# A change to a kernel

A Trainium2 kernel in Tile. Each change is traced through the code before it is run; then its result is given, and at the end why.

## The inputs

From the reference program:

~~~python
D_MODEL = 1024
BATCH = 1
SEQ = 1024
DEPTH = 1
MIX_WIDTH = D_MODEL
DIFF_WIDTH = MIX_WIDTH // 2
RET_WIDTH = MIX_WIDTH - DIFF_WIDTH
N_DIFF_HEADS = 4
DIFF_V_DIM = DIFF_WIDTH // N_DIFF_HEADS
DIFF_QK_DIM = DIFF_V_DIM // 2
N_RET_HEADS = 4
RET_V_DIM = RET_WIDTH // N_RET_HEADS
RET_QK_DIM = RET_V_DIM // 2
DIFF_QK_COLS = N_DIFF_HEADS * 2 * DIFF_QK_DIM
RET_QK_COLS = N_RET_HEADS * RET_QK_DIM
SPLIT_SIZES = (DIFF_QK_COLS, DIFF_QK_COLS, DIFF_WIDTH, RET_QK_COLS, RET_QK_COLS, RET_WIDTH, RET_WIDTH)
SPLIT_POINTS = (512, 1024, 1536, 1792, 2048, 2560)
IN_COLS = 3072
ROPE_THETA = 500000.0
ROPE_FRACTION = 4
RET_THETA = 10000.0
Q_BLOCK = 128
RET_CHUNK = 128
N_KEYS = 128
N_EXPERTS = N_KEYS * N_KEYS
PEER_HEADS = 8
PEER_TOPK = 16
PEER_KEY_DIM = 256
PEER_TOKEN_BLOCK = 128
EPS = 1e-6
kernel_name = 'hybrid_diffattn_retnet_peer_encoder'
_drawn_inputs = setup_inputs
def setup_inputs(seed: int = 0) -> dict:
    key = jax.random.key(seed)
    ks = jax.random.split(key, 16)
    f32 = jnp.float32
    nrm = jax.random.normal
    x = nrm(ks[0], (BATCH, SEQ, D_MODEL), f32)
    attn_norm_g = 1.0 + 0.02 * nrm(ks[1], (DEPTH, D_MODEL), f32)
    w_in = nrm(ks[2], (DEPTH, D_MODEL, IN_COLS), f32) * D_MODEL ** -0.5
    diff_lambda = 0.1 * nrm(ks[3], (DEPTH, 4, DIFF_QK_DIM), f32)
    diff_norm_g = 1.0 + 0.02 * nrm(ks[4], (DEPTH, DIFF_V_DIM), f32)
    gammas = 1.0 - jnp.exp2(-5.0 - jnp.arange(N_RET_HEADS, dtype=f32))
    base = jnp.log(-jnp.log(gammas))
    ret_log_decay = base[None, None, :] + 0.05 * nrm(ks[5], (DEPTH, 2, N_RET_HEADS), f32)
    ret_norm_g = 1.0 + 0.02 * nrm(ks[6], (DEPTH, N_RET_HEADS, RET_V_DIM), f32)
    w_out = nrm(ks[7], (DEPTH, MIX_WIDTH, D_MODEL), f32) * MIX_WIDTH ** -0.5
    ffn_norm_g = 1.0 + 0.02 * nrm(ks[8], (DEPTH, D_MODEL), f32)
    peer_w_query = nrm(ks[9], (DEPTH, D_MODEL, PEER_HEADS * PEER_KEY_DIM), f32) * D_MODEL ** -0.5
    peer_sub_keys = nrm(ks[10], (DEPTH, PEER_HEADS, 2, N_KEYS, PEER_KEY_DIM // 2), f32) * (PEER_KEY_DIM // 2) ** -0.5
    peer_u = nrm(ks[11], (DEPTH, N_EXPERTS, D_MODEL), f32) * D_MODEL ** -0.5
    peer_v = nrm(ks[12], (DEPTH, N_EXPERTS, D_MODEL), f32) * PEER_HEADS ** -0.5
    final_norm_g = 1.0 + 0.02 * nrm(ks[13], (D_MODEL,), f32)
    return {'x': x, 'attn_norm_g': attn_norm_g, 'w_in': w_in, 'diff_lambda': diff_lambda,
            'diff_norm_g': diff_norm_g, 'ret_log_decay': ret_log_decay, 'ret_norm_g': ret_norm_g,
            'w_out': w_out, 'ffn_norm_g': ffn_norm_g, 'peer_w_query': peer_w_query,
            'peer_sub_keys': peer_sub_keys, 'peer_u': peer_u, 'peer_v': peer_v,
            'final_norm_g': final_norm_g}
def setup_inputs(seed=0):
    import zlib
    import numpy as np
    out = dict(_drawn_inputs(seed))
    spreads = {}
    factors = {'diff_lambda': 5.582,
     'diff_norm_g': 10.19,
     'ret_norm_g': 11.058,
     'ffn_norm_g': 7.558,
     'final_norm_g': 20.765}
    for name, (base, spread) in spreads.items():
        noise = np.random.default_rng([zlib.crc32(name.encode()), seed]).standard_normal(out[name].shape)
        drawn = base * np.exp(spread * noise) if base else spread * noise
        out[name] = __import__('jax').numpy.asarray(drawn.astype(out[name].dtype))
    for name, factor in factors.items():
        out[name] = (out[name] * factor).astype(out[name].dtype)
    return out
~~~

## The kernel

This version passes the check below. Parts that the changes do not touch are left out, as marked.

~~~python
import math
from contextlib import ExitStack
import numpy as np
import concourse.bass as bass
import concourse.tile as tile
from concourse import mybir
from concourse.masks import make_identity
F32 = mybir.dt.float32
F32R = mybir.dt.float32r
I32 = mybir.dt.int32
BF16 = mybir.dt.bfloat16
U32 = mybir.dt.uint32
# ... lines 13 to 15 left out
PSUM = bass.MemoryType.PSUM
DRAM = bass.MemoryType.DRAM
P = 128
D = 1024
T = 1024
NT = T // P
DC = D // P
EPS = 1e-6
LAMBDA_INIT = 0.8 - 0.6 * math.exp(-0.3 * 0)
HP = 16
# ... lines 26 to 32 stand in the diff
EARLY = 1.0
# ... lines 34 to 40 stand in the diff
    nc = tc.nc
    V, S, G, PE = nc.vector, nc.scalar, nc.gpsimd, nc.tensor
    dbg = dbg or {}
    def bc(a, shape):
        return a.to_broadcast(shape)
    def split(hi, lo, src, scale=None):
        if scale is None:
            S.activation(hi, src, AF.Copy)
            V.tensor_tensor(lo, src, hi.bitcast(F32), op=ALU.subtract)
        else:
            S.activation(hi, src, AF.Copy, scale=scale)
            V.scalar_tensor_tensor(lo, src, scale, hi.bitcast(F32), op0=ALU.mult, op1=ALU.subtract)
    def mm3(out, ah, al, bh, bl, first, last):
        PE.matmul(out, ah, bh, start=first, stop=False)
        PE.matmul(out, ah, bl, start=False, stop=False)
        PE.matmul(out, al, bh, start=False, stop=last)
    with ExitStack() as top:
        const = top.enter_context(tc.tile_pool(name="const", bufs=1))
        dram = top.enter_context(tc.tile_pool(name="dram", bufs=1, space=DRAM))
        ident = const.tile([P, P], F32, name="ident")
# ... lines 61 to 67 left out
        v_dr = dram.tile([T, 2, 512], F32, name="v_dr")
        x1_dr = [dram.tile([P, D], F32, name=f"x1_dr{t}") for t in range(NT)]
        xn_dr = [dram.tile([P, D], F32, name=f"xn_dr{t}") for t in range(NT)]
        mixp = ExitStack()
        mx = mixp.enter_context(tc.tile_pool(name="mx", bufs=1))
        mixr = mx.tile([P, NT, 512], F32, name="mixr")
        kq = {}
        def load_k(h):
            kt = pk.tile([P, 2, 2, T], F32R, name="kt")
            qt = [pk.tile([P, 2, 512], F32R, name=f"qt{g}") for g in range(2)]
            k_dr = qk_dr["dk"][h].rearrange("s (m d) t -> d m s t", m=2)
            for u in range(2):
                s = slice(64 * u, 64 * u + 64)
                for m in range(2):
                    G.dma_start(kt[s, m], k_dr[:, m])
            kq[h] = kt, qt
        def load_q(h, g):
            q_dr = qk_dr["dq"][h].rearrange("s (m d) t -> s d m t", m=2)
            for u in range(2):
                s = slice(64 * u, 64 * u + 64)
                G.dma_start(kq[h][1][g][s], q_dr[u][:, :, g * 512:g * 512 + 512])
        with ExitStack() as es:
            rps = ExitStack()
            rp = rps.enter_context(tc.tile_pool(name="rp", bufs=1, side="right"))
            pa = es.enter_context(tc.tile_pool(name="pa", bufs=1))
            pw = es.enter_context(tc.tile_pool(name="pw", bufs=2))
            ps = es.enter_context(tc.tile_pool(name="pm", bufs=1, space=PSUM))
# ... lines 95 to 102 left out
            def consts():
                for n_, w in (("cos_r", 64), ("sin_r", 64), ("cos_d", 16), ("sin_d", 16)):
                    tabs[n_] = pa.tile([P, NT, w], F32, name=n_)
# ... lines 106 to 130 left out
            ones = pa.tile([P, 1], F32, name="ones")
# ... lines 132 to 137 left out
            def rope(t, x, n, half, nm):
# ... lines 139 to 141 left out
                t1 = pw.tile([P, n, w], F32, name="t1" + nm)
                t2 = pw.tile([P, n, w], F32, name="t2" + nm)
# ... lines 144 to 146 left out
                G.tensor_tensor(t2[:, :, half:w], g[:, :, 0:half],
                                bc(sin[:, t, None, half:w], [P, n, half]), op=ALU.mult)
                V.tensor_tensor(g[:, :, 0:w], t1, t2, op=ALU.add)
            def evac(nm, t, o):
                r = rsx[:, t:t + 1]
                if nm == "rqk":
                    S.activation(rqk[t][:, 0:256], o[:, 0:256], AF.Copy, scale=r)
                    S.activation(rqk[t][:, 256:512], o[:, 256:512], AF.Copy, scale=rsx8[:, t:t + 1])
                    rope(t, rqk[t], 8, 32, "r")
                elif nm == "rv":
                    S.activation(rv[t], o, AF.Copy, scale=r)
                elif nm == "rg":
                    S.activation(mixr[:, t], o, AF.Silu, scale=r)
                elif nm == "dv":
                    vs = pw.tile([P, 2, 512], F32R, name="vs")
                    split(vs[:, 0], vs[:, 1], o, r)
                    nc.sync.dma_start(v_dr[t * P:(t + 1) * P], vs.bitcast(F32))
                else:
                    qn = pw.tile([P, 512], F32, name="qn")
                    S.activation(qn, o, AF.Copy, scale=rsx8[:, t:t + 1] if nm == "dq" else r)
                    rope(t, qn, 8, 8, "d")
                    return qn
                return None
            def heads(nm, t, qn):
                p = ps.tile([P, 4, P], F32, name="tp")
                for h in range(4):
                    PE.transpose(p[:, h, :], qn[:, h * P:(h + 1) * P], ident)
                qs = pw.tile([P, 4, 2, P], F32R, name="qs")
                split(qs[:, :, 0], qs[:, :, 1], p)
                nc.sync.dma_start(qk_dr[nm].rearrange("h s p t -> p (h s) t")[:, :, t * P:(t + 1) * P],
                                  qs.rearrange("p h s t -> p (h s) t").bitcast(F32))
            st = [rp.tile([P, 4, P], F32, name=f"st{c}") for c in range(NT)]
            def retention():
# ... lines 180 to 182 left out
                for c in range(NT):
                    kd = pw.tile([P, 4, 2, 64], F32, name="kd")
# ... lines 185 to 204 left out
                for c in range(NT):
# ... lines 206 to 229 left out
                    po = ps.tile([P, 4, P], F32, name="ro")
# ... lines 231 to 236 left out
                    ce = pw.tile([P, 4, P], F32, name="ce")
                    V.tensor_tensor(ce, po, bc(mu[:, :, None], [P, 4, P]), op=ALU.subtract)
                    sq = pw.tile([P, 4, P], F32, name="sq", bufs=1)
                    S.activation(sq, ce, AF.Square)
                    sv = pw.tile([P, 4], F32, name="sv")
                    V.reduce_sum(sv, sq, axis=AX.X)
                    rs = pw.tile([P, 4], F32, name="rs")
                    tm = pw.tile([P, 4], F32, name="tm")
                    rsqrt(rs, sv, P, tm)
                    yield
                    sg = mixr[:, c]
                    V.tensor_tensor(ce, ce, bc(rs[:, :, None], [P, 4, P]), op=ALU.mult)
                    G.tensor_tensor(sg, sg, ret_g, op=ALU.mult)
                    G.tensor_tensor(sg, sg, ce.rearrange("p h d -> p (h d)"), op=ALU.mult)
            xs = {}
            def load_x(half, squares):
                xs["h"], xs["l"] = [], []
                for c in range(DC):
                    xr = pw.tile([P, 512], F32, name="xr")
                    nc.sync.dma_start(xr, ap["xT"][c * P:(c + 1) * P, half * 512:half * 512 + 512])
                    xh = pa.tile([P, 512], F32R, name=f"xh{c}", tag=f"xh{c}")
# ... lines 258 to 273 stand in the diff
            for gi, (half, nm) in enumerate(order):
                squares = ps.tile([P, 4, P], F32, name="ro") if gi in (0, 3) else None
                xg = iter(()) if half == at_half else load_x(half, squares)
                at_half = half
                os = [ps.tile([P, 512], F32, name="om", bufs=4) for _ in range(4)]
                for c2 in range(DC // 2):
                    for _ in range(2):
                        next(xg, None)
                    wr = pw.tile([P, 2, 512], F32, name="wr")
                    nc.sync.dma_start(wr, ap["w_in"][gidx[nm], c2])
                    wh = pw.tile([P, 2, 512], F32R, name="wh", bufs=4)
                    wl = pw.tile([P, 2, 512], F32R, name="wl", bufs=4)
                    split(wh, wl, wr)
                    ks = [(k, tt) for k in range(2) for tt in range(4)]
                    if c2 == DC // 2 - 1:
                        ks = [(k, tt) for tt in range(4) for k in range(2)]
# ... lines 290 to 304 left out
                if gi == 10:
                    for _ in ret:
                        pass
                    rps.close()
                    kqs = ExitStack()
                    pk = kqs.enter_context(tc.tile_pool(name="kq", bufs=2, side="right"))
                    load_k(0)
                    load_q(0, 0)
                for tt in range(4):
                    t = 4 * half + tt
                    qn = evac(nm, t, os[tt])
                    if qn is not None:
                        late.append((nm, t, qn))
# ... lines 318 to 337 stand in the diff
            l4 = lamt.rearrange("p (a b) d -> p a b d", b=2)
            V.tensor_tensor(lpr, l4[:, :, 0, :], l4[:, :, 1, :], op=ALU.mult)
            le = pc.tile([P, 2], F32, name="le")
            V.reduce_sum(le, lpr, axis=AX.X)
            S.activation(le, le, AF.Exp)
            nlam = pc.tile([P, 1], F32, name="nlam")
            V.tensor_tensor(nlam, le[:, 1:2], le[:, 0:1], op=ALU.subtract)
            V.tensor_scalar_add(nlam, nlam, -LAMBDA_INIT)
            dg = pc.tile([P, P], F32, name="dg")
            S.dma_start(dg, bc(ap["diff_g"], [P, P]))
            V.tensor_scalar_mul(dg, dg, 1.0 - LAMBDA_INIT)
            ah = [pc.tile([P, 4, 512], F32R, name=f"ah{k}", tag=f"ah{k}") for k in range(2)]
            al = [pc.tile([P, 4, 512], F32R, name=f"al{k}", tag=f"al{k}") for k in range(2)]
            vts, rc = {}, {}
            def load_v(h):
                vts[h] = pw.tile([P, 2, NT, P], F32R, name="vt")
                for u in range(2):
                    G.dma_start(vts[h][:, u],
                                      v_dr.rearrange("(t p) s c -> p s t c", p=P)[:, u, :, h * P:(h + 1) * P])
            def scores(h, g, t, between=None):
                kt, qt = kq[h][0], kq[h][1][g]
                tk = slice(t * P, t * P + P)
                if t == 0:
# ... lines 361 to 367 stand in the diff
                            PE.matmul(pq[:, ks], qt[:, m, tk], kt[:, m, r, ks], start=r == 0, stop=r == 1)
                    mxv = pw.tile([P, 1], F32, name="mxv", bufs=6)
                    V.tensor_reduce(mxv, pq, AX.X, ALU.max, negate=True)
                    em = pe.tile([P, T], F32, name="em")
                    se = pw.tile([P, 1], F32, name="se", bufs=6)
                    S.activation(em, pq, AF.Exp, bias=mxv, accum_out=se)
                    e.append(em)
                    sm.append(se)
                    if between is not None:
                        next(between, None)
                return e, sm
            def combine(h, g, t, e, sm):
                cf = pw.tile([P, 1], F32, name="cf", bufs=4)
                V.reciprocal(rc[h, g][:, t:t + 1], sm[0])
                V.reciprocal(cf, sm[1])
                V.scalar_tensor_tensor(cf, cf, sm[0], nlam, op0=ALU.mult, op1=ALU.mult)
                if t % 2:
                    V.scalar_tensor_tensor(e[0], e[1], cf, e[0], op0=ALU.mult, op1=ALU.add)
                else:
                    S.activation(e[1], e[1], AF.Copy, scale=cf)
                    G.tensor_tensor(e[0], e[0], e[1], op=ALU.add)
                return e[0]
# ... lines 390 to 396 stand in the diff
            def values(h, out):
                vt = vts[h]
                po = ps.tile([P, 512], F32, name="avp", bufs=1)
                for j in range(NT):
                    mm3(po, vt[:, 0, j], vt[:, 1, j], ah[j // 4][:, j % 4], al[j // 4][:, j % 4],
                        j == 0, j == NT - 1)
                    if j == 3:
                        yield
                oT = pw.tile([P, 512], F32, name="oT", bufs=1)
                S.activation(oT, po, AF.Copy)
                out.append(oT)
            def norm(h, g, oT):
                p = ps.tile([P, 4, P], F32, name="avp", bufs=1)
                for t in range(4):
                    PE.transpose(p[:, t, :], oT[:, t * P:t * P + P], ident)
                at = pw.tile([P, 4, P], F32, name="at", bufs=1)
                V.tensor_tensor(at, p, bc(rc[h, g][:, :, None], [P, 4, P]), op=ALU.mult)
                sq = pw.tile([P, 4, P], F32, name="asq", bufs=1)
                S.activation(sq, at, AF.Square)
                sv = pw.tile([P, 4], F32, name="asv")
                V.reduce_sum(sv, sq, axis=AX.X)
                rs = pw.tile([P, 4], F32, name="ars")
                tm = pw.tile([P, 4], F32, name="atm")
                rsqrt(rs, sv, P, tm)
# ... lines 421 to 434 stand in the diff
                    vg = values(done[0], oT)
                if u + 2 < len(units):
                    sc[u + 2] = scores(*units[u + 2], vg)
                if vg is not None:
                    for _ in vg:
                        pass
                if 0 <= u < len(units):
                    h, g, t = units[u]
                    if g == 0 and t == 1 and h < 3:
                        load_k(h + 1)
# ... lines 445 to 456 stand in the diff
                nc.sync.dma_start(dbg["mix"][t * P:(t + 1) * P, 0:512], mixa[:, t])
                nc.sync.dma_start(dbg["mix"][t * P:(t + 1) * P, 512:1024], mixr[:, t])
        nB = len(SETS["B"])
        wB = nB * P
        px = top.enter_context(tc.tile_pool(name="px", bufs=1, side="right"))
# ... lines 462 to 467 stand in the diff
        def turned(ps, nm, i, xn, tag):
            hs = slice(i * P, i * P + P)
            for k in range(2):
                p = ps.tile([P, 4, P], F32, name=tag)
                for j in range(4):
                    PE.transpose(p[:, j, :], xn[:, (4 * k + j) * P:(4 * k + j + 1) * P], ident)
                split(nT[nm][0][:, 4 * k:4 * k + 4, hs], nT[nm][1][:, 4 * k:4 * k + 4, hs], p)
        w = (nB + 1) // 2 * P
        SEGS = [[("B", 0, w)], [("B", w, wB), ("A0", 0, P)]]
        def query(pool, ps, segs, wh, wl, tag, aside):
            n = sum(e - b for seg in segs for _, b, e in seg)
# ... lines 479 to 481 left out
            for seg in segs:
                w = sum(e - b for _, b, e in seg)
                pq = ps.tile([P, w], F32, name=tag[0], bufs=tag[1])
                o = 0
                for nm, b, e in seg:
                    for c in range(DC):
                        mm3(pq[:, o:o + e - b], wh[:, c], wl[:, c], nT[nm][0][:, c, b:e], nT[nm][1][:, c, b:e],
                            c == 0, c == DC - 1)
                    o += e - b
                if aside:
                    q = pool.tile([P, w], F32, name="pqr")
                    S.activation(q, pq, AF.Copy)
                    S.activation(qh[:, at:at + w], pq, AF.Copy)
                    G.tensor_tensor(ql[:, at:at + w], q, qh[:, at:at + w].bitcast(F32), op=ALU.subtract)
                else:
# ... lines 497 to 551 stand in the diff
                    nc.sync.dma_start(xn_dr[t], xn)
                if "x1" in dbg:
# ... lines 554 to 584 stand in the diff
            return pool.tile([P, n, 8, TOPK], F32, name=f"sel{k}")
        def chosen(sel, i, j):
            ei, ej = [o[:, i].rearrange("p h k -> p (h k)") for o in sel[:2]]
            V.scalar_tensor_tensor(idx[:, j], ei, float(P), ej, op0=ALU.mult, op1=ALU.add)
        def experts(sel, n, segs, pq_, pw, ps, wb, tags, bufs, first=None):
            iot = pw.tile([P, TOPK, TOPK], BF16, name="iot", bufs=1)
            G.iota(iot, pattern=[[1, TOPK], [0, TOPK]], base=0, channel_multiplier=0,
                   allow_small_or_imprecise_dtypes=True)
            def top16(vals, idxs, s, n, nm):
                V.max(vals[:, 0:8], s)
                V.max_index(idxs[:, 0:8], vals[:, 0:8], s)
# ... lines 596 to 606 stand in the diff
                return cs
            def choose(h, cs, ti):
                tif = pw.tile([P, n, 2, TOPK], BF16, name="tif")
                V.tensor_copy(tif.rearrange("p n a k -> p (n a k)"), ti.rearrange("p n a k -> p (n a k)"))
                bv = pw.tile([P, n, TOPK], F32, name="bv")
# ... lines 612 to 617 stand in the diff
                ex = pw.tile([P, n, TOPK], F32, name="ex")
                V.tensor_scalar(f(ex), f(bp), 72.0, 0.0, op0=ALU.subtract, op1=ALU.max)
                tw = pw.tile([P, n, TOPK], F32, name="tw")
                V.tensor_scalar(f(tw), f(r8), 1.0, 0.0, op0=ALU.subtract, op1=ALU.max)
                row = pw.tile([P, n, TOPK], BF16, name="row")
                V.tensor_tensor(f(row), f(tw), f(ex), op=ALU.add)
                tc_ = pw.tile([P, n, TOPK], F32, name="tc_")
                V.scalar_tensor_tensor(f(tc_), f(r8), 2.0, f(r8), op0=ALU.is_ge, op1=ALU.mult)
                V.scalar_tensor_tensor(f(tc_), f(tc_), -8.0, f(bp), op0=ALU.mult, op1=ALU.add)
# ... lines 627 to 685 stand in the diff
        def halves(pool, a, bufs=2, tag="ur", queue=None):
            uh = pool.tile([P, DC, P], F32R, name="uh")
            ul = pool.tile([P, DC, P], F32R, name="ul")
            if tag == "ur":
                rooms = [(0, DC, pool.tile([P, DC, P], F32, name="ur", bufs=bufs))]
            else:
                rooms = [(b, b + 4, pool.tile([P, 512], F32, name=tag).rearrange("p (c e) -> p c e", e=P)) for b in (0, 4)]
            for b, e, ur in rooms:
                (queue or nc.sync).dma_start(ur, ap["ut"][a][:, b:e])
                S.activation(uh[:, b:e], ur, AF.Copy)
                G.tensor_tensor(ul[:, b:e], ur, uh[:, b:e].bitcast(F32), op=ALU.subtract)
            return uh, ul
        def products(ps, hf, bufs, uh, ul):
            w = wB // parts
            for r in range(parts):
                cs = slice(r * w, r * w + w)
                pa = ps.tile([P, w], F32, name="pa", bufs=bufs)
                for c in range(DC):
                    mm3(pa, uh[:, c], ul[:, c], nh[:, c, cs], nl[:, c, cs], c == 0, c == DC - 1)
                S.activation(hf[:, cs], pa, AF.Gelu)
# ... lines 706 to 712 stand in the diff
                            ("pq", "psc"), (3, 2), first)
            todo = list(BEFORE)
            def ahead():
                if todo:
                    a = todo.pop(0)
                    hf = pw.tile([P, wB], F32, name="hf")
                    products(ps, hf, 1, *halves(pw, a))
                    nc.sync.dma_start(hf_dr[BEFORE.index(a)], hf)
            for n, _ in enumerate(steps):
# ... lines 722 to 729 left out
        with ExitStack() as es:
            pc = es.enter_context(tc.tile_pool(name="gc", bufs=1))
            pw = es.enter_context(tc.tile_pool(name="gw", bufs=4))
            pg_ = es.enter_context(tc.tile_pool(name="gs", bufs=2))
            ps = es.enter_context(tc.tile_pool(name="gps", bufs=2, space=PSUM))
# ... lines 735 to 769 left out
        gp = top.enter_context(tc.tile_pool(name="gp", bufs=1, side="right"))
        late = {}
        def tail(t, o):
            pt, fin_g = late["pt"], late["fin_g"]
            sq = pt.tile([P, D], F32, name="rows2", bufs=ROWS2)
            sv = pt.tile([P, 1], F32, name="fsv", bufs=3)
            S.activation(sq, o, AF.Square, accum_out=sv)
            rs = pt.tile([P, 1], F32, name="frs", bufs=3)
            tm = pt.tile([P, 1], F32, name="ftm", bufs=3)
# ... lines 779 to 781 left out
        def later(ps):
            rest = SETS["A"][1:]
            with tc.tile_pool(name="se", bufs=1, side="right") as pe:
                n = len(rest)
                if n:
                    nT["A"] = [pe.tile([P, DC, n * P], F32R, name=n_) for n_ in ("nThA", "nTlA")]
                    for i, t in enumerate(rest):
                        xn = gp.tile([P, D], F32, name="rows", bufs=ROWS)
                        nc.sync.dma_start(xn, xn_dr[t])
                        turned(ps, "A", i, xn, "e2")
# ... lines 792 to 798 stand in the diff
            late["fin_g"] = late["pt"].tile([P, D], F32, name="fin_g")
            S.dma_start(late["fin_g"], bc(ap["fin_g"], [P, D]))
        def gather_tiles(other):
            count = [0]
            def rows(table, idx):
                count[0] += 1
                if late and count[0] % 2:
                    u = late["pt"].tile([P, D], F32, name="rows2", bufs=ROWS2)
                else:
                    u = gp.tile([P, D], F32, name="rows", bufs=ROWS)
# ... lines 809 to 811 left out
            for i, t in enumerate(SETS["A"]):
                xn = gp.tile([P, D], F32, name="xng")
# ... lines 814 to 832 left out
        with ExitStack() as es:
            pu = es.enter_context(tc.tile_pool(name="du", bufs=2))
            pc = es.enter_context(tc.tile_pool(name="dc", bufs=1))
            pd = es.enter_context(tc.tile_pool(name="dw", bufs=2))
            ps = es.enter_context(tc.tile_pool(name="dps", bufs=1, space=PSUM))
# ... lines 838 to 881 left out
            def up(g, k, hs):
                ks = slice(512 * k, 512 * k + 512)
# ... lines 884 to 898 left out
            for a in range(P):
                cur = nxt
# ... lines 901 to 960 left out
~~~

## The check

Each version is built for the chip and then run in the instruction-level simulator with its race detector on. The run must end, and the outputs must be finite and agree with the reference within bounds. A version can fail by a data race, a semaphore race, a deadlock, NaN or inf, wrong values, a read of memory that it has not written, or a refusal by the build. The simulator fills memory that was never written with NaN and refuses most reads of bytes that still belong to an earlier tile. Tile gives a tile its slot at its first write; tiles of one tag take their slots in the order in which the code first writes them, while other ready work may be reordered; a deadlock over slots is found when the kernel is built.

## Change 1, to the kernel above

~~~diff
--- before.py
+++ after.py
@@ -26,7 +26,13 @@
 TOPK = 16
 NCAND = 80
 NG = 3
-SETS = {"A": list(range(NG)), "B": list(range(NG, NT))}
+SQ = 4
+PV = 1
+MV = 0
+LATE = 1
+LT = 0
+AE = 5
+SETS = {"A": list(range(NT - NG, NT)), "B": list(range(NT - NG))}
 GB = 4
 RATE = 6.0
 EVERY = 6
@@ -34,7 +40,12 @@
 ROWS = 5
 BEFORE = (15, 40, 65, 90, 115)
 AT = (8, 15)
-ROWS_OUT = (4, 5, 6, 7, 0, 1, 2, 3)
+WO_R = (-2, -1, 0, 1)
+WO_A = (27, 28, 29, 30)
+RET0 = 2
+RET2 = ()
+RX = 2
+RV = ()
 ROWS2 = 6
 GROUPS = (("rqk", 1536), ("rv", 2048), ("rg", 2560), ("dq", 0), ("dk", 512), ("dv", 1024))
 def peer_layer(tc, ap, dbg=None):
@@ -258,16 +269,22 @@
                     xl = pa.tile([P, 512], F32R, name=f"xl{c}", tag=f"xl{c}")
                     split(xh, xl, xr, attn_g[:, c:c + 1])
                     if squares is not None:
-                        sq = pw.tile([P, 512], F32, name="xsq")
-                        G.tensor_tensor(sq, xr, xr, op=ALU.mult)
-                        for t in range(4):
-                            PE.matmul(squares[:, 0, t:t + 1], sq[:, t * P:t * P + P], ones,
-                                      start=c == 0 and t == 0, stop=c == DC - 1 and t == 3)
+                        sq = pw.tile([P, 512], F32, name="xsq", bufs=3)
+                        if c % SQ:
+                            S.activation(sq, xr, AF.Square)
+                        else:
+                            G.tensor_tensor(sq, xr, xr, op=ALU.mult)
+                        if c:
+                            G.tensor_tensor(sq, sq, total, op=ALU.add)
+                        total = sq
+                        if c == DC - 1:
+                            for t in range(4):
+                                PE.matmul(squares[:, 0, t:t + 1], sq[:, t * P:t * P + P], ones, start=t == 0, stop=t == 3)
                     xs["h"].append(xh)
                     xs["l"].append(xl)
                     yield
             order = [(1, "rqk"), (1, "rv"), (1, "rg"), (0, "rqk"), (0, "rv"), (0, "rg"), (0, "dq"), (0, "dk"), (0, "dv"),
-                     (1, "dk"), (1, "dq"), (1, "dv")]
+                     (1, "dk"), (1, "dv"), (1, "dq")]
             gidx = {n_: i for i, (n_, _) in enumerate(GROUPS)}
             ret = retention()
             credit, at_half, late = 0.0, None, []
@@ -318,20 +335,22 @@
         mixa = mixp.enter_context(tc.tile_pool(name="mxa", bufs=1)).tile([P, NT, 512], F32, name="mixa")
         wop = ExitStack()
         wo0 = wop.enter_context(tc.tile_pool(name="wo0", bufs=1))
-        wo1 = wop.enter_context(tc.tile_pool(name="wo1", bufs=1))
+        pm = wop.enter_context(tc.tile_pool(name="om", bufs=2))
         woh, wol = {}, {}
-        def load_wo(pool, c, lo):
+        def load_wo(c):
             wr = wo0.tile([P, D], F32, name="wor")
             nc.sync.dma_start(wr, ap["w_out"][c * P:(c + 1) * P, :])
-            woh[c] = pool.tile([P, D], F32R, name=f"woh{c}")
-            wol[c] = pool.tile([P, D], F32R, name=f"wol{c}")
+            woh[c] = wo0.tile([P, D], F32R, name=f"woh{c % 4}")
+            wol[c] = wo0.tile([P, D], F32R, name=f"wol{c % 4}")
             S.activation(woh[c], wr, AF.Copy)
-            lo.tensor_tensor(wol[c], wr, woh[c].bitcast(F32), op=ALU.subtract)
+            G.tensor_tensor(wol[c], wr, woh[c].bitcast(F32), op=ALU.subtract)
         with ExitStack() as es:
-            pe = es.enter_context(tc.tile_pool(name="ae", bufs=6))
+            pe = es.enter_context(tc.tile_pool(name="ae", bufs=AE))
             pw = es.enter_context(tc.tile_pool(name="aw", bufs=2))
             pc = es.enter_context(tc.tile_pool(name="ac", bufs=1))
             ps = es.enter_context(tc.tile_pool(name="aps", bufs=2, space=PSUM))
+            scps = ExitStack()
+            psc = scps.enter_context(tc.tile_pool(name="scps", bufs=2, space=PSUM, side="right"))
             lamt = pc.tile([P, 4, 64], F32, name="lamt")
             S.dma_start(lamt, bc(ap["diff_lambda"], [P, 256]).rearrange("p (a d) -> p a d", d=64))
             lpr = pc.tile([P, 2, 64], F32, name="lpr")
@@ -361,7 +380,7 @@
                     rc[h, g] = pw.tile([P, 4], F32, name="rcs", bufs=3)
                 e, sm = [], []
                 for m in range(2):
-                    pq = ps.tile([P, T], F32, name="scp")
+                    pq = psc.tile([P, T], F32, name="scp")
                     for k in range(2):
                         ks = slice(512 * k, 512 * k + 512)
                         for r in range(2):
@@ -390,7 +409,7 @@
             def turn(t, aa):
                 tk = slice(t * P, t * P + P)
                 for k in range(2):
-                    p = ps.tile([P, 4, P], F32, name="trp", bufs=3)
+                    p = ps.tile([P, 4, P], F32, name="trp", bufs=2)
                     for j in range(4):
                         PE.transpose(p[:, j, :], aa[:, (4 * k + j) * P:(4 * k + j + 1) * P], ident)
                     split(ah[k][:, :, tk], al[k][:, :, tk], p)
@@ -421,14 +440,49 @@
                 G.tensor_tensor(at, at, bc(rs[:, :, None], [P, 4, P]), op=ALU.mult)
                 G.tensor_tensor(mixa[:, 4 * g:4 * g + 4, h * P:(h + 1) * P], at,
                                 bc(dg[:, None, :], [P, 4, P]), op=ALU.mult)
+            def turn_mix(mix, t, p):
+                mh = pm.tile([P, 4, P], F32R, name="mh")
+                ml = pm.tile([P, 4, P], F32R, name="ml")
+                for j in range(4):
+                    PE.transpose(p[:, j, :], mix[:, t, j * P:(j + 1) * P], ident)
+                split(mh, ml, p)
+                return mh, ml
+            def add(o, t, r):
+                mh, ml = turned_mix[t]
+                ks = slice(512 * r, 512 * r + 512)
+                for c in range(4):
+                    mm3(o, mh[:, c], ml[:, c], woh[c][:, ks], wol[c][:, ks], c == 0, c == 3)
+                return o
+            def retained():
+                for t in range(NT):
+                    mh, ml = turn_mix(mixr, t, ps.tile([P, 4, P], F32, name="rpp", bufs=1))
+                    yield
+                    for r in range(2):
+                        ks = slice(512 * r, 512 * r + 512)
+                        xt = pw.tile([P, 512], F32, name="rxt", bufs=RX)
+                        nc.sync.dma_start(xt, ap["x"][t * P:(t + 1) * P, ks])
+                        po = ps.tile([P, 512], F32, name="rpp", bufs=1)
+                        for j in range(4):
+                            mm3(po, mh[:, j], ml[:, j], woh[4 + j][:, ks], wol[4 + j][:, ks], j == 0, j == 3)
+                        if r in RV:
+                            V.tensor_tensor(xt, po, xt, op=ALU.add)
+                        else:
+                            xp = pw.tile([P, 512], F32, name="rxp", bufs=1)
+                            S.activation(xp, po, AF.Copy)
+                            G.tensor_tensor(xt, xp, xt, op=ALU.add)
+                        nc.sync.dma_start(x1_dr[t][:, ks], xt)
+                        yield
             units = [(h, g, t) for h in range(4) for g in range(2) for t in range(4)]
             load_q(0, 1)
             load_v(0)
             sc, aas = {}, {}
+            rpart = retained()
             done, oT = None, []
             for u in range(-2, len(units) + 1):
                 if oT:
                     norm(*done, oT.pop())
+                if u in WO_R:
+                    load_wo(4 + WO_R.index(u))
                 vg = None
                 if u > 0 and u % 4 == 0:
                     done = units[u - 1][:2]
@@ -445,12 +499,25 @@
                         load_q(h + 1, 0)
                         load_q(h + 1, 1)
                         load_v(h + 1)
-                    if u >= 12 and u % 4 == 0:
-                        load_wo(wo0 if u < 28 else wo1, ROWS_OUT[(u - 12) // 4], G)
+                    if u >= RET0:
+                        next(rpart, None)
+                        if u in RET2:
+                            next(rpart, None)
+                    if u in WO_A:
+                        load_wo(WO_A.index(u))
                     turn(t, aas.pop(u))
                 if u + 2 < len(units):
                     aas[u + 2] = combine(*units[u + 2], *sc.pop(u + 2))
+            scps.close()
+            oops = ExitStack()
+            poo = oops.enter_context(tc.tile_pool(name="oops", bufs=4, space=PSUM, side="right"))
+            todo = [(nm, i, t) for nm in ("B", "A") for i, t in enumerate(SETS[nm])]
+            turned_mix, ahead = {}, {}
+            for _, _, t in todo[:2]:
+                turned_mix[t] = turn_mix(mixa, t, ps.tile([P, 4, P], F32, name="trp", bufs=2))
             norm(3, 1, oT.pop())
+            for _, _, t in todo[:2]:
+                ahead[t] = [add(poo.tile([P, 512], F32, name="oop"), t, r) for r in range(2)]
         kqs.close()
         if "mix" in dbg:
             for t in range(NT):
@@ -462,6 +529,9 @@
         nT = {"B": [px.tile([P, DC, wB], F32R, name=n_) for n_ in ("nThB", "nTlB")]}
         idx = px.tile([P, NG, P], I32, name="idx")
         gate = px.tile([P, NG, P], F32, name="gate")
+        oes = ExitStack()
+        pow_ = oes.enter_context(tc.tile_pool(name="ow", bufs=2))
+        pc = oes.enter_context(tc.tile_pool(name="oc", bufs=1))
         p0 = ExitStack()
         pn = p0.enter_context(tc.tile_pool(name="pn", bufs=1, side="right"))
         nT["A0"] = [pn.tile([P, DC, P], F32R, name=n_) for n_ in ("nTh0", "nTl0")]
@@ -497,55 +567,32 @@
                     split(qh[:, at:at + w], ql[:, at:at + w], pq)
                 at += w
             return qh, ql
-        def weights(pool, hp, wb):
-            wr = pool.tile([P, 9, P], F32, name="wqr", bufs=wb)
+        def weights(pool, hp):
+            wr = pool.tile([P, 9, P], F32, name="wqr")
             nc.sync.dma_start(wr, ap["wq"][hp])
-            wh = pool.tile([P, 9, P], F32R, name="wqh", bufs=wb)
-            wl = pool.tile([P, 9, P], F32R, name="wql", bufs=wb)
+            wh = pool.tile([P, 9, P], F32R, name="wqh")
+            wl = pool.tile([P, 9, P], F32R, name="wql")
             S.activation(wh, wr, AF.Copy)
             G.tensor_tensor(wl, wr, wh.bitcast(F32), op=ALU.subtract)
             return wh, wl
         pw0 = p0.enter_context(tc.tile_pool(name="wq0", bufs=1, side="right"))
         with ExitStack() as es:
-            pm = es.enter_context(tc.tile_pool(name="om", bufs=2))
-            pm1 = es.enter_context(tc.tile_pool(name="om1", bufs=1))
-            pw = es.enter_context(tc.tile_pool(name="ow", bufs=2, side="right"))
-            pc = es.enter_context(tc.tile_pool(name="oc", bufs=1))
             ps = es.enter_context(tc.tile_pool(name="ops", bufs=2, space=PSUM))
             ffn_g = pc.tile([P, D], F32, name="ffn_g")
-            S.dma_start(ffn_g, bc(ap["ffn_g"], [P, D]))
-            todo = [(nm, i, t) for nm in ("B", "A") for i, t in enumerate(SETS[nm])]
-            open_, turned_mix = {}, {}
-            def turn_mix(t, k):
-                mh = pm.tile([P, 4, P], F32R, name=f"mh{k}")
-                ml = pm.tile([P, 4, P], F32R, name=f"ml{k}")
-                p = ps.tile([P, 4, P], F32, name="otp")
-                for j in range(4):
-                    PE.transpose(p[:, j, :], (mixa, mixr)[k][:, t, j * P:(j + 1) * P], ident)
-                split(mh, ml, p)
-                turned_mix[t, k] = mh, ml
-            def add(t, k):
-                mh, ml = turned_mix.pop((t, k))
-                if k:
-                    open_[t] = [ps.tile([P, 512], F32, name="oop", bufs=5) for _ in range(2)]
-                for j in range(4):
-                    c = 4 * k + j
-                    for r in range(2):
-                        ks = slice(512 * r, 512 * r + 512)
-                        mm3(open_[t][r], mh[:, j], ml[:, j], woh[c][:, ks], wol[c][:, ks], c == 4, c == 3)
+            nc.sync.dma_start(ffn_g, bc(ap["ffn_g"], [P, D]))
             def project(nm, t):
-                xt = pw.tile([P, D], F32, name="xres")
-                S.dma_start(xt, ap["x"][t * P:(t + 1) * P, :])
-                add(t, 0)
-                for r, o in enumerate(open_.pop(t)):
+                xt = pow_.tile([P, D], F32, name="xres")
+                nc.sync.dma_start(xt, x1_dr[t])
+                for r in range(2):
                     ks = slice(512 * r, 512 * r + 512)
+                    o = ahead[t][r] if t in ahead else add(poo.tile([P, 512], F32, name="oop"), t, r)
                     V.tensor_tensor(xt[:, ks], o, xt[:, ks], op=ALU.add)
                 nc.sync.dma_start(x1_dr[t], xt)
-                sv = pw.tile([P, 1], F32, name="osv")
-                xn = pw.tile([P, D], F32, name="xn")
+                sv = pow_.tile([P, 1], F32, name="osv")
+                xn = pow_.tile([P, D], F32, name="xn")
                 S.activation(xn, xt, AF.Square, accum_out=sv)
-                rs = pw.tile([P, 1], F32, name="ors")
-                tm = pw.tile([P, 1], F32, name="otm")
+                rs = pow_.tile([P, 1], F32, name="ors")
+                tm = pow_.tile([P, 1], F32, name="otm")
                 rsqrt(rs, sv, D, tm)
                 V.scalar_tensor_tensor(xn, xt, rs, ffn_g, op0=ALU.mult, op1=ALU.mult)
                 if nm == "A":
@@ -554,31 +601,21 @@
                     nc.sync.dma_start(dbg["x1"][t * P:(t + 1) * P, :], xt)
                     nc.sync.dma_start(dbg["xn"][t * P:(t + 1) * P, :], xn)
                 return xn
-            t0, t1 = todo[0][2], todo[1][2]
-            turn_mix(t0, 1)
-            turn_mix(t1, 1)
-            add(t0, 1)
-            load_wo(pm1, 1, V)
-            turn_mix(t0, 0)
-            for c in (2, 3):
-                load_wo(pc, c, V)
-            add(t1, 1)
             last = None
             for u, (nm, i, t) in enumerate(todo):
                 if u + 2 < len(todo):
-                    turn_mix(todo[u + 2][2], 1)
+                    t2 = todo[u + 2][2]
+                    turned_mix[t2] = turn_mix(mixa, t2, ps.tile([P, 4, P], F32, name="otp"))
                 xn = project(nm, t)
                 if u == 1:
-                    first = weights(pw0, 0, 1)
-                if u + 1 < len(todo):
-                    turn_mix(todo[u + 1][2], 0)
-                if u + 2 < len(todo):
-                    add(todo[u + 2][2], 1)
+                    first = weights(pw0, 0)
                 if last is not None:
                     turned(ps, *last, "otp")
                     if last[0] == "A0":
                         first = first, query(pn, ps, SEGS, *first, ("pq", 1), False)
                 last = (nm, i, xn) if nm == "B" else ("A0", 0, xn) if i == 0 else None
+        oes.close()
+        oops.close()
         wop.close()
         mixp.close()
         def slots(pool, n, k):
@@ -596,11 +633,11 @@
                 s2 = pw.tile([P, n], F32, name="s2" + nm)
                 V.match_replace(s2, vals[:, 0:8], s, -3.4e38)
                 V.max(vals[:, 8:16], s2)
-                V.max_index(idxs[:, 8:16], vals[:, 8:16], s2)
+                return V.max_index(idxs[:, 8:16], vals[:, 8:16], s2).ins
             def pairs(tv):
                 cs = pw.tile([P, n, NCAND], F32, name="cs")
                 V.tensor_tensor(cs[:, :, 0:16], bc(tv[:, :, 0, 0:1], [P, n, 16]), tv[:, :, 1, :], op=ALU.add)
-                G.tensor_tensor(cs[:, :, 16:72].rearrange("p n (r w) -> p n r w", w=8),
+                (V if PV else G).tensor_tensor(cs[:, :, 16:72].rearrange("p n (r w) -> p n r w", w=8),
                                 bc(tv[:, :, 0, 1:8, None], [P, n, 7, 8]),
                                 bc(tv[:, :, 1, None, 0:8], [P, n, 7, 8]), op=ALU.add)
                 V.tensor_tensor(cs[:, :, 72:80], tv[:, :, 0, 8:16], bc(tv[:, :, 1, 0:1], [P, n, 8]), op=ALU.add)
@@ -612,6 +649,9 @@
                 bp = pw.tile([P, n, TOPK], U32, name="bp")
                 for t in range(n):
                     top16(bv[:, t], bp[:, t], cs[:, t], NCAND, "c")
+                be = pw.tile([P, n, TOPK], F32, name="be")
+                V.tensor_tensor(be, bv, bc(bv[:, :, 0:1], [P, n, TOPK]), op=ALU.subtract)
+                S.activation(be, be, AF.Exp)
                 f = lambda a: a.rearrange("p n k -> p (n k)")
                 r8 = pw.tile([P, n, TOPK], U32, name="r8")
                 V.tensor_scalar(f(r8), f(bp), 3, None, op0=ALU.logical_shift_right)
@@ -627,59 +667,79 @@
                 col = pw.tile([P, n, TOPK], BF16, name="col")
                 V.tensor_tensor(f(col), f(tc_), f(ex), op=ALU.subtract)
                 sh = [P, n, TOPK, TOPK]
+                last = h == 7
+                def summed(a, eq):
+                    en = G if a and not last else V
+                    for m in (8, 4, 2):
+                        en.tensor_tensor(eq[:, :, 0:m], eq[:, :, 0:m], eq[:, :, m:2 * m], op=ALU.add)
+                    en.tensor_tensor(sel[a][:, :, h], eq[:, :, 0], eq[:, :, 1], op=ALU.add)
+                eqs = []
                 for a, pl in ((0, row), (1, col)):
                     eq = pw.tile(sh, BF16, name="eq")
                     V.tensor_tensor(eq, bc(pl[:, :, None, :], sh), bc(iot[:, None, :, :], sh), op=ALU.is_equal)
-                    last = h == 7
-                    (V if last and not a else G).tensor_tensor(eq, eq, bc(tif[:, :, a, :, None], sh), op=ALU.mult)
-                    for m in (8, 4, 2):
-                        (G if a and not last else V).tensor_tensor(eq[:, :, 0:m], eq[:, :, 0:m], eq[:, :, m:2 * m], op=ALU.add)
-                    (G if a and not last else V).tensor_tensor(sel[a][:, :, h], eq[:, :, 0], eq[:, :, 1], op=ALU.add)
+                    (V if not a and (last or MV) else G).tensor_tensor(eq, eq, bc(tif[:, :, a, :, None], sh), op=ALU.mult)
+                    if wb > 1 and LATE:
+                        eqs.append((a, eq))
+                    else:
+                        summed(a, eq)
                 g3 = sel[2][:, :, h]
-                be = pw.tile([P, n, TOPK], F32, name="be")
-                V.tensor_tensor(be, bv, bc(bv[:, :, 0:1], [P, n, TOPK]), op=ALU.subtract)
-                S.activation(be, be, AF.Exp)
                 sm = pw.tile([P, n], F32, name="gsm")
                 V.reduce_sum(sm, be, axis=AX.X)
                 V.reciprocal(sm, sm)
                 V.tensor_tensor(g3, be, bc(sm[:, :, None], [P, n, TOPK]), op=ALU.mult)
+                yield
+                for p in eqs:
+                    summed(*p)
             def q_of(w):
                 return query(pw, ps, segs, *w, (tags[0], bufs[0]), wb > 1)
-            ws = {hp: weights(pq_, hp, wb) for hp in range(first is not None, wb)}
+            ws = {hp: weights(pq_[hp % wb], hp) for hp in range(first is not None, wb)}
             if first is not None:
                 ws[0], cur = first
             else:
                 cur = q_of(ws[0])
-            waiting = None
+            waiting, summing = None, iter(())
             for hp in range(HP):
                 if hp % 2 == 0:
                     tv = pw.tile([P, n, 2, TOPK], F32, name="tv")
                     ti = pw.tile([P, n, 2, TOPK], U32, name="ti")
                 (qh, ql), (wh, wl) = cur, ws[hp]
                 more = hp + 1 < HP
-                if wb > 1 and more and hp:
+                if wb > 1 and more and hp > 1:
                     cur = q_of(ws[hp + 1])
                 yield
                 sc = ps.tile([P, n, P], F32, name=tags[1], bufs=bufs[1])
                 for t in range(n):
                     s = slice(t * P, t * P + P)
                     mm3(sc[:, t], qh[:, s], ql[:, s], wh[:, 8], wl[:, 8], True, True)
-                if wb > 1 and more and not hp:
-                    cur = q_of(ws[1])
+                if wb > 1 and more and hp < 2:
+                    cur = q_of(ws[hp + 1])
                 if hp + wb < HP:
-                    ws[hp + wb] = weights(pq_, hp + wb, wb)
+                    ws[hp + wb] = weights(pq_[hp % wb], hp + wb)
                 for t in range(n):
-                    top16(tv[:, t, hp % 2], ti[:, t, hp % 2], sc[:, t], P, "s")
+                    top = top16(tv[:, t, hp % 2], ti[:, t, hp % 2], sc[:, t], P, "s")
+                    if t == LT or not t:
+                        ltop = top
                 if hp % 2:
+                    if wb > 1:
+                        with tc.issue_after(ltop):
+                            for _ in summing:
+                                pass
+                    else:
+                        for _ in summing:
+                            pass
                     waiting = hp // 2, pairs(tv), ti
                 elif waiting:
-                    choose(*waiting)
+                    summing = choose(*waiting)
+                    next(summing)
+                    if not LATE:
+                        next(summing, None)
                     waiting = None
                 if wb == 1 and more:
                     yield
                     cur = q_of(ws[hp + 1])
             yield
-            choose(*waiting)
+            for _ in choose(*waiting):
+                pass
         nh, nl = nT["B"]
         parts = 1 if nB <= 4 else 2
         hf_dr = dram.tile([max(1, len(BEFORE)), P, wB], F32, name="hf_dr")
@@ -706,7 +766,7 @@
         early = ExitStack()
         selE = [slots(early.enter_context(tc.tile_pool(name=f"sel{k}", bufs=1)), nB + 1, k) for k in range(3)]
         with ExitStack() as es:
-            pq_ = es.enter_context(tc.tile_pool(name="swq", bufs=3))
+            pq_ = {k: es.enter_context(tc.tile_pool(name=f"swq{k}", bufs=1)) for k in (1, 2, 0)}
             pw = es.enter_context(tc.tile_pool(name="sw", bufs=2))
             ps = es.enter_context(tc.tile_pool(name="sps", bufs=2, space=PSUM))
             steps = experts(selE, nB + 1, SEGS, pq_, pw, ps, 3,
@@ -792,7 +852,7 @@
                         yield
                     sel = [slots(pe, n, k) for k in range(2)]
                     sel.append(gate[:, 1:].rearrange("p n (h k) -> p n h k", k=TOPK))
-                    yield from experts(sel, n, [[("A", 0, n * P)]], pe, pe, ps, 1, ("e2", "e2"), (1, 1))
+                    yield from experts(sel, n, [[("A", 0, n * P)]], [pe], pe, ps, 1, ("e2", "e2"), (1, 1))
                     for i in range(n):
                         chosen(sel, i, i + 1)
             late["pt"] = top.enter_context(tc.tile_pool(name="pt", bufs=1, side="right"))
~~~

### Trace

1. The diff, in order.
 - Constants: `SETS` becomes A=[5,6,7], B=[0..4]; tuning names are added.
 - `load_x`: `xsq` gets 3 buffers, the squares are summed in SBUF by `total`, and the matmuls into `squares` run only at c=7.
 - `order`: the last two entries swap, so (1,"dv") is gi 10 and (1,"dq") is gi 11.
 - `load_wo`: one pool, names `woh{c % 4}`; pool `om` opens earlier.
 - Attention: `ae` has 5 buffers, the `scp` tiles move to pool `scps`, and `trp` has 2 buffers.
 - New `turn_mix`, `add`, `retained` with tags `mh`, `ml`, `rpp`, `rxt`, `rxp`; `x1_dr` receives a partial sum.
 - After the loop, pool `oops` (4 banks) and `ahead`.
 - Projection: `project` reads `x1_dr`; pools `ow` and `oc` move.
 - PEER: `weights` has one pool per slot, `choose` becomes a generator, `be` is computed earlier, `tc.issue_after` is used.

2. Squares. At c=0 `G.tensor_tensor(sq, xr, xr...)` writes the tile and `total = sq`. At c=1 `S.activation(sq, xr, AF.Square)` fills a second tile, then `sq + total` runs in place. At c=3 the first slot is reused; its last reader was the add at c=1. With 3 slots and at most 2 live, the ring moves. At c=7, four matmuls use `start=t == 0`. They write columns 0..3 of one bank; the first clears the bits of the bank and the other three overwrite where the bits are clear, which the Trainium skill states for a zero region. The sums are complete.

3. The order swap. Which code turns the `dq` tiles of half 1 into `qk_dr["dq"]`? `evac` for `dq` only ends in `return qn`; the DRAM write is in `heads`. The loop does `late.append((nm, t, qn))`, so `heads` must run at a later point. Lines 290 to 304 are left out. They lie before the `if gi == 10:` block and before the `evac` loop of the same trip, so a drain there can only see entries of earlier groups.

4. Run the last trips of the old order. gi 9 is `dk`: it appends t=4..7. gi 10 is `dq`: the place before `evac` can drain the `dk` entries, then `dq` t=4..7 is appended. gi 11 is `dv`: the place before `evac` can drain the `dq` entries; `dv` returns None and appends nothing. The list can be empty at the loop's end.

5. Run the new order. gi 9 `dk` appends t=4..7. gi 10 `dv` can drain them, in time for `load_k(0)`, and appends nothing. gi 11 `dq` appends t=4..7 in its `evac` loop, which is the last thing of the last trip. Is there a drain after it? Line numbers settle this: `order` is at 269, `ks = [(k, tt) for tt...` at 289, `if gi == 10:` at 305, `late.append` at 317. The hunk headed `-318,20` begins with `mixa = mixp.enter_context(...)`, so 318 follows 317 directly. All of 318 onward up to the attention loop is printed, and no `heads` call appears. The name `late` is later rebound with `late = {}`. The pools `pw` and `ps` that `heads` uses close with that block as well.

6. Who reads the bytes? Before the attention loop `load_q(0, 1)` issues `G.dma_start(kq[h][1][g][s], q_dr[u][:, :, g * 512:g * 512 + 512])` with g=1, so columns 512..1023 of `qk_dr["dq"]`. `heads("dq", t, ...)` writes columns `t * P:(t + 1) * P`; t=0..3 covers 0..511. Columns 512..1023 belong to t=4..7, whose calls are missing. No other printed line writes `qk_dr["dq"]`. The build has no need to complain; the DMA reads memory that was never written. The values then enter `PE.matmul(pq[:, ks], qt[:, m, tk], ...)` at unit (0,1,0) and would turn scores, exponentials and outputs into NaN.

7. Attention PSUM, bank by bank. `scp` is [P,1024] fp32, 2 banks × 2 = 4. `avp` 1, `trp` 2, `rpp` 1. The total is 8. After `scps.close()` the `oop` tiles take 4. In the projection `otp` takes 2 and `pq` is 384×4=1536 bytes, 1 bank; with `oop` that is 7. It fits.

8. `retained` against `load_wo`. `WO_R` loads c=4..7 at u=-2,-1,0,1. `next(rpart)` runs from u=2; three yields for each of 8 tiles make 24 steps, the last at u=25. `WO_A` loads c=0..3 at 27..30, and `woh{c % 4}` reuses slots whose readers are already issued. No slot ring closes.

9. `mh`/`ml` with 2 buffers: `retained` is finished, then `todo[:2]` takes both slots. Their `add` calls precede the loop, and the third `turn_mix` takes the first slot after `add` of t0 has read it. The `oop` tiles: 4 in `ahead`, and the fifth comes at the third `project`, when both tiles of t0 have been read by `V.tensor_tensor`. This closes.

10. `x1_dr` round trip: both 512-column halves are written by `nc.sync.dma_start(x1_dr[t][:, ks], xt)` in `retained`, and `project` reads the whole. The skill says one queue does not order a DMA read after a DMA write; Tile's tracked dependency adds the semaphore on the tile. `G.tensor_tensor(xt, xp, xt...)` reads only SBUF, since `xp` was copied by `S`, so the PSUM rule for GpSimd holds.

11. PEER. At hp=2, `summing = choose(...)` and `next(summing)` run; at hp=3 the rest runs before `pairs`. `sel[a][:, :, 6]` for h=6 is finished at hp=15, and h=7 is drained by `for _ in choose(*waiting)`. `eq` has 2 buffers, two tiles live across the yield, both summed before the next `choose`. The path closes.

12. Weighing. The other places examined close. The missing `heads` calls for (1,"dq") hold on every schedule, because any drain in the omitted lines precedes the last append. The forecast is that the load of the second half of q reads DRAM columns that nothing has written; NaN in the scores is the consequence of that read and the nearest rival description.

Verdict before the run: it reads memory that it has not written, or goes out of bounds (chance of passing: 6 in 100).

### Result

The version produced NaN or inf.

~~~text
NonfiniteError: dq_dr_67 has 65536 nan elements, 100%
~~~

## Trying a fix

Steps 3 to 6 found this. The 65536 NaN elements are 64 × 2 × 512, one `load_q` DMA with g=1 from `dq_dr_67`; 100% fits columns 512..1023 never written. The line ending `order` is the fault: with "dv" last, the likely drain in omitted lines catches "dq".

~~~diff
--- before.py
+++ after.py
@@ -285,5 +285,5 @@
                     yield
             order = [(1, "rqk"), (1, "rv"), (1, "rg"), (0, "rqk"), (0, "rv"), (0, "rg"), (0, "dq"), (0, "dk"), (0, "dv"),
-                     (1, "dk"), (1, "dv"), (1, "dq")]
+                     (1, "dk"), (1, "dq"), (1, "dv")]
             gidx = {n_: i for i, (n_, _) in enumerate(GROUPS)}
             ret = retention()
~~~

The half-1 `dq` entries are appended at gi 10, and the drain before `evac` at gi 11 can write their columns, as in the passing kernel; `dv` appends nothing. No tile or bank is added. The remaining risk is a second fault hidden behind the NaN, in the retention projection, the moved pools or the split `choose`. The traced counts close there, so passing is likely. Chance of passing: 88 in 100.

The patched version passed the check.

The run confirms that the restored order lets the simulator check pass; the patched version was not run on a chip. The patch cures the fault and gives up one part of the change, the swap of the last two groups. The drain that both texts of the try rely on is in left-out lines, so it is inferred: the passing kernel must call `heads` after the append at gi 10, and lines 290 to 304 are the only left-out lines of the loop that run then. No hunk of the change was tested alone. Another mend would be to call `heads` for the entries still in `late` after the loop, before `pw` and `ps` close and before `load_q(0, 1)`. It would keep the swap, and it was not run.

## Why change 1 failed

The deciding rule comes from the code: an entry appended in the last trip has no later drain. In the version before the change `late.append` stands too, but (1, "dv") comes last, returns None and appends nothing, which leaves a trip for the "dq" entries; the drain itself is in left-out lines. A chip would be harmed (not run): by the code half of the queries would be whatever DRAM held.

The trace in hindsight. The verdict named the fault rightly but not the reported class: it said a read of memory not written, and the result is NaN or inf, which step 12 held as the nearest rival. Steps 3 to 6 hold and decide the case. Step 6 carried the NaN on to scores and outputs; the message stops at the DRAM buffer already. Step 9 tested the ring of `mh` only to the third `turn_mix`; the fifth takes the slot of `todo[2]` before the `add` that reads it is written in the code. The patched version keeps those lines and passed, so that ring, the PSUM count, the `x1_dr` round trip and the PEER path held in the check, and only there.

To carry over. When a change reorders a loop whose results are appended to a list and finished in a later trip, check that the new last trip appends nothing or that something drains the list after the loop.
